# A change to a kernel

A Trainium2 kernel in raw Bass. Each change is traced through the code before it is run; then its result is given, and at the end why.

## The inputs

From the reference program:

~~~python
D_MODEL = 1024
BATCH = 1
SEQ = 256
DEPTH = 1
DEC_BATCH = 1
DEC_SEQ = 64
PAST_LEN = 512
CHUNK = 64
D_MIX = D_MODEL
GLA_HEADS = 4
GLA_WIDTH = D_MIX // 2
GLA_DV = GLA_WIDTH // GLA_HEADS
GLA_DK = GLA_DV // 2
GLA_KW = GLA_HEADS * GLA_DK
GATE_RANK = 16
GATE_TAU = 16.0
POOL_WIDTH = D_MIX - GLA_WIDTH
POOL_GROUPS = 4
POOL_GC = POOL_WIDTH // POOL_GROUPS
POOL_WINDOWS = (2, 4, 8, 16)
POOL_BUF = max(POOL_WINDOWS) - 1
SPLITS = (GLA_KW, 2 * GLA_KW, 2 * GLA_KW + GLA_WIDTH, 2 * GLA_KW + 2 * GLA_WIDTH,
          2 * GLA_KW + 2 * GLA_WIDTH + GATE_RANK)
D_IN = 2 * GLA_KW + 2 * GLA_WIDTH + GATE_RANK + POOL_WIDTH
N_MEM = 256
MEM_HEADS = 4
MEM_HD = D_MODEL // MEM_HEADS
N_EXPERTS = 32
TOP_K = 4
D_FF = D_MODEL
SWIGLU_ALPHA = 1.702
SWIGLU_LIMIT = 7.0
MOE_BLOCK = 128
EPS = 1e-6
kernel_name = "hymba_gla_pool_memxattn_moe_stream_step"
_drawn_inputs = setup_inputs
def setup_inputs(seed: int = 0) -> dict:
    key = jax.random.key(seed)
    ks = iter(jax.random.split(key, 40))
    f32 = jnp.float32
    def nrm(shape, s):
        return jax.random.normal(next(ks), shape, f32) * s
    def gain(n):
        return 1.0 + 0.05 * jax.random.normal(next(ks), (DEPTH, n), f32)
    return {
        "x_prompt": nrm((BATCH, SEQ, D_MODEL), 1.0),
        "x_sample": nrm((DEC_BATCH, DEC_SEQ, D_MODEL), 1.0),
        "mem_prompt": nrm((BATCH, N_MEM, D_MODEL), 1.0),
        "state_gla": nrm((DEPTH, DEC_BATCH, GLA_HEADS, GLA_DK, GLA_DV), 0.5),
        "state_pool": nrm((DEPTH, DEC_BATCH, POOL_BUF, POOL_WIDTH), 1.0),
        "cache_mem_k": nrm((DEPTH, DEC_BATCH, N_MEM, MEM_HEADS, MEM_HD), 1.0),
        "cache_mem_v": nrm((DEPTH, DEC_BATCH, N_MEM, MEM_HEADS, MEM_HD), 1.0),
        "norm_mix": gain(D_MODEL),
        "w_in": nrm((DEPTH, D_MODEL, D_IN), D_MODEL ** -0.5),
        "w_gate": nrm((DEPTH, GATE_RANK, GLA_KW), GATE_RANK ** -0.5),
        "b_gate": nrm((DEPTH, GLA_KW), 0.1),
        "gla_gain": gain(GLA_WIDTH),
        "pool_w": nrm((DEPTH, POOL_GROUPS, POOL_GC, POOL_GC), POOL_GC ** -0.5),
        "pool_scale": gain(POOL_WIDTH),
        "w_out": nrm((DEPTH, D_MIX, D_MODEL), D_MIX ** -0.5),
        "norm_mem_q": gain(D_MODEL),
        "norm_mem_kv": gain(D_MODEL),
        "w_mq": nrm((DEPTH, D_MODEL, D_MODEL), D_MODEL ** -0.5),
        "w_mk": nrm((DEPTH, D_MODEL, D_MODEL), D_MODEL ** -0.5),
        "w_mv": nrm((DEPTH, D_MODEL, D_MODEL), D_MODEL ** -0.5),
        "w_mo": nrm((DEPTH, D_MODEL, D_MODEL), D_MODEL ** -0.5),
        "norm_moe": gain(D_MODEL),
        "w_router": nrm((DEPTH, D_MODEL, N_EXPERTS), D_MODEL ** -0.5),
        "b_router": nrm((DEPTH, N_EXPERTS), 0.01),
        "w_up": nrm((DEPTH, N_EXPERTS, D_MODEL, 2 * D_FF), D_MODEL ** -0.5),
        "b_up": nrm((DEPTH, N_EXPERTS, 2 * D_FF), 0.01),
        "w_down": nrm((DEPTH, N_EXPERTS, D_FF, D_MODEL), D_FF ** -0.5),
        "b_down": nrm((DEPTH, N_EXPERTS, D_MODEL), 0.01),
        "norm_final": gain(D_MODEL)[0],
    }
def setup_inputs(seed=0):
    import zlib
    import numpy as np
    out = dict(_drawn_inputs(seed))
    spreads = {}
    factors = {'norm_mem_q': 2.783, 'b_up': 8.0, 'b_down': 8.0}
    for name, (base, spread) in spreads.items():
        noise = np.random.default_rng([zlib.crc32(name.encode()), seed]).standard_normal(out[name].shape)
        drawn = base * np.exp(spread * noise) if base else spread * noise
        out[name] = __import__('jax').numpy.asarray(drawn.astype(out[name].dtype))
    for name, factor in factors.items():
        out[name] = (out[name] * factor).astype(out[name].dtype)
    return out
~~~

## The kernel

This version passes the check below. Parts that the changes do not touch are left out, as marked.

~~~python
from contextlib import ExitStack, contextmanager
import concourse.bass as bass
from concourse import mybir
F32 = mybir.dt.float32
F32R = mybir.dt.float32r
I32 = mybir.dt.int32
ALU = mybir.AluOpType
ACT = mybir.ActivationFunctionType
AX = mybir.AxisListType
P = 128
D = 1024
KT = D // P
LP, LS = 256, 64
NT = LP + LS
TILES = [(0, 128), (128, 128), (256, 64)]
HEADS, DK, DV = 4, 64, 128
KW, GW = HEADS * DK, HEADS * DV
RANK = 16
CHUNK = 64
NCH = NT // CHUNK
POOL = 512
BUF = 15
UP_P, UP_S = BUF + LP, BUF + LS
UPAD = UP_P + UP_S
NMEM, AH, AHD = 256, 4, 256
E = 32
SLOTS = 64
NBLK = NT // SLOTS
EPS = 1e-6
O_ORDER = (2, 0, 1)
SAMPLE = 4
CHOSEN = 1024
LOWEST = -3.0e38
SCORES = (0, 2, SAMPLE, 1, 3)
COL = dict(q=0, k=KW, v=2 * KW, g=2 * KW + GW, r=2 * KW + 2 * GW, u=2 * KW + 2 * GW + RANK)
class Jobs:
    def __init__(self, table):
        self.job, self.order, count = {}, [], {"A": 0, "D": 0}
        for n, (name, last) in enumerate(table):
            count[last] += 1
            self.job[name] = (n, last, count[last])
            self.order.append((last, count[last]))
    def bank(self, name):
        return self.job[name][0] % 8
    def filled_at(self, name):
        return self.job[name][0] + 1
    def freed_at(self, name):
        return self.job[name][1:]
    def occupant_before(self, name):
        n = self.job[name][0]
        return self.order[n - 8] if n >= 8 else None
# ... lines 52 to 79 left out
def build(nc, a, o):
    J = Jobs(job_table())
    with ExitStack() as ctx:
        sems = {}
        def S(name):
            if name not in sems:
                sems[name] = ctx.enter_context(nc.semaphore(name))
            return sems[name]
        ps = ctx.enter_context(nc.psum_tensor("ps", [P, 8, 512], F32))
        REGIONS = (("A", 0, 16384), ("B", 16384, 16384), ("D", 32768, 8192), ("P", 40960, 12248))
        region = []
        for name, at, n in REGIONS:
            offset = -(-nc.sbuf_base // 32) * 32
            plain = ctx.enter_context(nc.sbuf_tensor("region" + name, [P, n], F32))
            region.append((at, n, plain, nc.alloc_sbuf_tensor_at("rounded" + name, [P, n], F32R, offset=offset)))
        def place(at, n, which):
            for start, size, *tensors in region:
                if start <= at < start + size:
                    assert at + n <= start + size
                    return tensors[which][:, at - start:at - start + n]
        def reg(at, n):
            return place(at, n, 0)
        def parts(at, n, k=KT):
            return place(at, n, 1).rearrange("p (k f) -> p k f", k=k)
# ... lines 104 to 109 left out
        def take(n):
            nonlocal c
            r = reg(c, n); c += n
            return r
# ... lines 114 to 145 left out
        gsum = small[:, 118:121]
        nover = small[:, 121:122]
        over_i = small[:, 122:123].bitcast(I32)
        sst = small[:, 123:129]
# ... lines 150 to 181 left out
        at = RA
        def takeA(n):
            nonlocal at
            r = reg(at, n); at += n
            return r
# ... lines 187 to 193 left out
        AT = takeA(1536).rearrange("p (i h t) -> p i h t", i=3, h=4)
# ... lines 195 to 220 left out
        def square_in(g):
            return (f"piece_in{g - 2}", 32) if g >= 8 else (f"wsq_in{g % 4}", 16 * (g // 4 + 1))
# ... lines 223 to 225 left out
        aoH, aoL = gxH, gxL
        Hm = reg(GX_at, 3072).rearrange("p (i d) -> p i d", i=3)
        acc = reg(GX_at + 3072, 3072).rearrange("p (i d) -> p i d", i=3)
        x_at = GX_at + 6144
        U = reg(XT_at, 1024)
        XG = U[:, 0:512]
# ... lines 232 to 237 left out
        YH = [place(YH_at, 512, 1), place(x_at, 512, 1)]
        Y, YL = reg(x_at + 512, 1024), place(x_at + 512, 1024, 1)
        OH = reg(OH_at, 384).rearrange("p (i s) -> p i s", i=3)
        GT = place(GT_at, NT, 1)
# ... lines 242 to 257 left out
        def took(eng, name):
            eng.wait_ge(filled, J.filled_at(name))
        def has(eng, name):
            last, n = J.freed_at(name)
            eng.wait_ge(freed[last], n)
# ... lines 263 to 269 left out
        def high(act, part, whole):
            return act.activation(part, whole, ACT.Copy)
        def low(dve, part, whole, upper):
            return dve.tensor_tensor(part, whole, upper.bitcast(F32), ALU.subtract)
        def product3(pe, out, lhs, rhs, start, stop):
            (lh, ll), (rh, rl) = lhs, rhs
            for n, (l_, r_) in enumerate(((lh, rl), (ll, rh), (lh, rh))):
                ins = pe.matmul(out, l_, r_, start=start and n == 0, stop=stop and n == 2)
            return ins
        def score_col(j):
            return 8 if j == SAMPLE else 4 * (j // 2) + 2 * (j % 2)
        def sample_rows(x):
            return x[:, :, LP:NT].rearrange("p (b g) l -> p b g l", b=2)
        def bank(name, n=512, rows=P):
            return ps[0:rows, J.bank(name), 0:n]
        PAIRS = E // 2
        FIRST_IN_ORDER = E - 4
        LAST_DOWN = ((0, 0, 4), (0, 4, 4), (1, 0, 2), (1, 2, 2), (1, 4, 2), (1, 6, 2))
        def up_src(e):
            src = a["w_up"]
            src = src[bass.ds(e, 1)] if not isinstance(e, int) else src[e:e + 1]
            return src.rearrange("a p k f -> p (a k) f")
        def down_src(e):
            src = a["w_down"]
            src = src[bass.ds(e, 1)] if not isinstance(e, int) else src[e:e + 1]
            return src.rearrange("a p k f -> p (a k) f")
        def over_experts(eng, one):
            one(0, 0, 0, True, False)
            one(1, 1, 0, False, False)
            with eng.Fori(1, PAIRS - 2) as i:
                for h in range(2):
                    one(i * 2 + h, h, i, False, False)
            one(E - 4, 0, PAIRS - 2, False, False)
            one(E - 3, 1, PAIRS - 2, False, False)
            one(E - 2, 0, PAIRS - 1, False, False)
            one(E - 1, 1, PAIRS - 1, False, True)
        @contextmanager
        def overflowing(eng):
            eng.wait_ge(S("overflow"), 1)
            with eng.If(eng.value_load(over_i[0:1, 0:1], min_val=0, max_val=1) > 0):
                yield
        def block_counts(e, b):
            n = b - 1
            return E + e * (NBLK - 1) + n, n % 2, PAIRS + e * ((NBLK - 1) // 2) + n // 2
        def moe_sync(sp):
            def down_in_order(e, c_):
                sp.wait_ge(S("down_done"), e * 2 - 1 + c_)
                sp.dma_start(wdn[:, 4 * c_:4 * c_ + 4, :], down_src(e)[:, 4 * c_:4 * c_ + 4, :]
                             ).then_inc(S(f"down_in{c_}"), 16)
            def one(e, h, pair, first, last):
                if isinstance(e, int) and e == E - 1:
                    sp.wait_ge(S("up_done"), (E - 1) * 4)
                    for c_, (f, k0, nk) in enumerate(LAST_DOWN):
                        sp.dma_start(wlast[:, f, k0:k0 + nk, :], a["w_down_last"][:, f, k0:k0 + nk, :]
                                     ).then_inc(S(f"piece_in{c_}"), 16)
                    return
                if isinstance(e, int) and e >= FIRST_IN_ORDER:
                    for c_ in range(2):
                        down_in_order(e, c_)
                if isinstance(e, int) and e + 2 >= E:
                    return
                for c_ in range(4):
                    sp.wait_ge(S("up_done"), e * 4 + c_ + 1)
                    sp.dma_start((upA, upB)[h][:, 2 * c_:2 * c_ + 2, :], up_src(e + 2)[:, 2 * c_:2 * c_ + 2, :]
                                 ).then_inc(S(f"up{'AB'[h]}_in{c_}"), 16)
            over_experts(sp, one)
            with overflowing(sp):
                sp.wait_ge(S("down_done"), E * 2)
                with sp.Fori(0, E) as e:
                    for c_ in range(4):
                        sp.wait_ge(S("up_done"), (E + e * (NBLK - 1)) * 4)
                        sp.dma_start(upA[:, 2 * c_:2 * c_ + 2, :], up_src(e)[:, 2 * c_:2 * c_ + 2, :]
                                     ).then_inc(S(f"upA_in{c_}"), 16)
                    sp.wait_ge(S("down_done"), (E + e * (NBLK - 1)) * 2)
                    for c_ in range(2):
                        sp.dma_start(wdn[:, 4 * c_:4 * c_ + 4, :], down_src(e)[:, 4 * c_:4 * c_ + 4, :]
                                     ).then_inc(S(f"down_in{c_}"), 16)
                sp.wait_ge(S("up_done"), E * NBLK * 4)
            for i, (t0, n) in enumerate(TILES):
                sp.wait_ge(S("y_left"), i + 1)
                sp.wait_ge(S("y_right"), i + 1)
                dst = o["y_p"][0, t0:t0 + n, :] if i < 2 else o["y_s"][0]
                sp.dma_start(dst, acc[0:n, i, :]).then_inc(S("y_out"), 16)
            sp.wait_ge(S("y_out"), 48)
            sp.wait_ge(S("k_out"), 16)
            sp.wait_ge(S("v_out"), 16)
            sp.wait_ge(S("states_out"), 32)
            sp.wait_ge(S("hist_out"), 32)
        def gather(pe, at_bank, h):
            for i, (t0, n) in enumerate(TILES):
                for hd in range(2):
                    ins = pe.matmul(ps[64 * hd:64 * hd + 64, at_bank, :], OH[0:n, i, SLOTS * h:SLOTS * h + SLOTS],
                                    Hm[0:n, i, 512 * hd:512 * hd + 512], start=(i == 0), stop=(i == 2))
            return ins
        def gather_part(pe, i, f):
            n = TILES[i][1]
            for hd in range(2):
                ins = pe.matmul(ps[64 * hd:64 * hd + 64, 7 - f, 256 * f:256 * f + 256], OH[0:n, i, 0:SLOTS],
                                Hm[0:n, i, 512 * hd + 256 * f:512 * hd + 256 * f + 256], start=(i == 0), stop=(i == 2))
            return ins
        def gather_turn(pe, at_bank, quarters=range(4)):
            for q in quarters:
                ins = pe.transpose(ps[:, at_bank, 128 * q:128 * q + 128], XG[:, 128 * q:128 * q + 128], ident[:, :])
            return ins
        def slots_turn(pe, at_bank, e, ne):
            for i, (t0, n) in enumerate(TILES):
                pe.transpose(ps[:, at_bank, t0:t0 + n], OH[0:n, i, :], ident[0:n, 0:n])
            for i in range(3):
                g = Gm[:, i, e:e + ne] if isinstance(e, int) else Gm[:, i, bass.ds(e, ne)]
                ins = pe.matmul(ps[:, at_bank, NT:NT + ne], OH[:, i, :], g, start=(i == 0), stop=(i == 2))
            return ins
        def up_product(pe, w, k0, nk):
            for k in range(k0, k0 + nk):
                for n_ in range(2):
                    for half in range(2):
                        ins = pe.matmul(ps[64 * half:64 * half + 64, n_, :], XTe[:, k % 4, k // 4, :],
                                        w[:, k, 1024 * half + 512 * n_:1024 * half + 512 * n_ + 512],
                                        start=(k == 0), stop=(k == KT - 1))
            return ins
        def up_turn(pe, f0, nf):
            for f in range(f0, f0 + nf):
                ins = pe.transpose(ps[:, 2 + f // 4, 128 * (f % 4):128 * (f % 4) + 128], U[:, 128 * f:128 * f + 128],
                                   ident[:, :])
            return ins
        def down_product(pe, w, k0, nk, rows=lin, at_bank=6):
            for k in range(k0, k0 + nk):
                for n_ in range(2):
                    ins = pe.matmul(ps[64 * n_:64 * n_ + 64, at_bank, :], rows[:, k, :],
                                    w[:, k, 512 * n_:512 * n_ + 512], start=(k == 0), stop=(k == KT - 1))
            return ins
        def combine(pe, i, at_bank=4):
            t0, n = TILES[i]
            for n_ in range(2):
                pe.matmul(ps[0:n, at_bank + n_, :], GT[:, t0:t0 + n], YL[:, 512 * n_:512 * n_ + 512], start=True, stop=False)
                ins = pe.matmul(ps[0:n, at_bank + n_, :], GT[:, t0:t0 + n], YH[n_], start=False, stop=True)
            return ins
        def down_bias(pe, i):
            t0, n = TILES[i]
            for n_ in range(2):
                ins = pe.matmul(ps[0:n, 4 + n_, :], gate_stack[:, t0:t0 + n], bias_stack[:, 512 * n_:512 * n_ + 512],
                                start=True, stop=True)
            return ins
        def moe_tensor(pe):
            has(pe, "x2_7")
            pe.wait_ge(S("first_slots"), 1)
            for i in range(3):
                pe.wait_ge(S("Hm"), i + 1)
                ins = gather_part(pe, i, 0)
                if i == 2:
                    ins.then_inc(S("first_half"), 1)
                ins = gather_part(pe, i, 1)
            ins.then_inc(S("gathered"), 1)
            pe.wait_ge(S("first_half"), 2)
            gather_turn(pe, 7, (0, 1)).then_inc(S("first_half"), 1)
            pe.wait_ge(S("gather_read"), 1)
            gather_turn(pe, 6, (2, 3)).then_inc(S("gather_turned"), 1)
            has(pe, "rank")
            def down(e, c_):
                pe.wait_ge(S(f"down_in{c_}"), (e + 1) * 16)
                down_product(pe, wdn, 4 * c_, 4).then_inc(S("down_done"), 1)
            def turn(e):
                pe.wait_ge(S("up_read"), e + 1)
                up_turn(pe, 0, KT).then_inc(S("up_turned"), 1)
            def gates_turn():
                pe.wait_ge(S("gates"), 3)
                for i, (t0, n) in enumerate(TILES):
                    ins = pe.transpose(ps[0:96, 4, t0:t0 + n], gpad[0:n, i, :], ident[0:n, 0:n])
                ins.then_inc(S("gates_turned"), 1)
            def up(e, h, pair, c_):
                pe.wait_ge(S(f"up{'AB'[h]}_in{c_}"), (pair + 1) * 16)
                up_product(pe, (upA, upB)[h], 2 * c_, 2).then_inc(S("up_done"), 1)
            def expert_0():
                pe.wait_ge(S("first_half"), 4)
                up(0, 0, 0, 0)
                pe.wait_ge(S("tokens_in"), 1)
                up(0, 0, 0, 1)
                pe.wait_ge(S("slots"), 1)
                gather(pe, 7, 1).then_inc(S("gathered"), 1)
                up(0, 0, 0, 2)
                pe.wait_ge(S("gather_read"), 2)
                gather_turn(pe, 7).then_inc(S("gather_turned"), 1)
                up(0, 0, 0, 3)
            def expert_1():
                pe.wait_ge(S("tokens_in"), 2)
                pe.wait_ge(S("up_read"), 1)
                up(1, 1, 0, 0)
                turn(0)
                gates_turn()
                pe.wait_ge(S("Gm"), 3)
                slots_turn(pe, 7, 0, 2).then_inc(S("slots_turned"), 1)
                for c_ in range(1, 4):
                    up(1, 1, 0, c_)
                    if c_ == 1:
                        pe.wait_ge(S("bias_low"), 2)
                    else:
                        pe.wait_ge(S("combined"), c_ - 1)
                    down_bias(pe, c_ - 1).then_inc(S("combine"), 1)
                pe.wait_ge(S("slots"), 2)
                pe.wait_ge(S("slots_read"), 1)
                gather(pe, 7, 0).then_inc(S("gathered"), 1)
                pe.wait_ge(S("act"), 1)
                down(0, 0)
                pe.wait_ge(S("gather_read"), 3)
                gather_turn(pe, 7).then_inc(S("gather_turned"), 1)
                down(0, 1)
                turn(1)
            def one(e, h, pair, first, last):
                if isinstance(e, int) and e < 2:
                    return (expert_0, expert_1)[e]()
                pe.wait_ge(S("tokens_in"), e + 1)
                if h == 1:
                    slots_turn(pe, 7, e - 1, 2).then_inc(S("slots_turned"), 1)
                pe.wait_ge(S("up_read"), e)
                for c_ in range(4):
                    up(e, h, pair, c_)
                    if h == 1 and c_ < 3:
                        if c_ == 0:
                            pe.wait_ge(S("y_read"), e - 1)
                        pe.wait_ge(S("combined"), pair * 3 + c_)
                        combine(pe, c_).then_inc(S("combine"), 1)
                if last:
                    turn(e)
                else:
                    if h == 1:
                        pe.wait_ge(S("slots"), pair + 2)
                        pe.wait_ge(S("slots_read"), pair + 1)
                    gather(pe, 7, 1 - h).then_inc(S("gathered"), 1)
                pe.wait_ge(S("act"), e)
                pe.wait_ge(S("y_read"), e - 1)
                down(e - 1, 0)
                if not last:
                    pe.wait_ge(S("gather_read"), e + 2)
                    gather_turn(pe, 7).then_inc(S("gather_turned"), 1)
                down(e - 1, 1)
                if not last:
                    turn(e)
            over_experts(pe, one)
            pe.wait_ge(S("act"), E)
            pe.wait_ge(S("slots_read"), PAIRS)
            def last_pieces(c0, c1):
                for c_ in range(c0, c1):
                    pe.wait_ge(S(f"piece_in{c_}"), 32)
                    f, k0, nk = LAST_DOWN[c_]
                    for k in range(k0, k0 + nk):
                        for q in range(2):
                            ins = pe.matmul(ps[64 * q:64 * q + 64, 7 - f, 0:256], lin_last[:, k, :],
                                            wlast[:, f, k, 256 * q:256 * q + 256], start=(k == 0), stop=(k == KT - 1))
                return ins
            def combine_half(f, signal):
                for i, (t0, n) in enumerate(TILES):
                    b = ps[0:n, 4 - 2 * i + f, :]
                    pe.matmul(b, GT[:, t0:t0 + n], YH[f], start=True, stop=False)
                    pe.matmul(b, GT[:, t0:t0 + n], YL[:, 512 * f:512 * f + 512], start=False, stop=True
                              ).then_inc(S(signal), 1)
# ... lines 524 to 560 left out
        def moe_act(act):
            def slots_read(pair, upper, last=False):
                for half in range(2):
                    col = NT + (upper if half else 0)
                    act.activation(gate_col[64 * half:64 * half + 64, :], ps[64 * half:64 * half + 64, 7, col:col + 1],
                                   ACT.Copy).then_inc(S("gate_col"), 1)
                if last:
                    act.activation(gate_low, ps[64:128, 7, NT + 1:NT + 2], ACT.Copy).then_inc(S("gate_low"), 1)
                act.activation(GT[:, :], ps[:, 7, 0:NT], ACT.Copy).then_inc(S("slots_read"), 1)
                act.wait_ge(S("gate_col"), pair * 2 + 2)
            def rows_read(n, h, copied):
                r = slice(64 * h, 64 * h + 64)
                for n_ in range(2):
                    act.activation(Y[r, 512 * n_:512 * n_ + 512], ps[64 * n_:64 * n_ + 64, 6, :], ACT.Copy
                                   ).then_inc(S("y_whole"), 1)
                for n_ in range(2):
                    act.wait_ge(S("y_whole"), copied + n_ + 1)
                    act.activation(YH[n_][r, :], Y[r, 512 * n_:512 * n_ + 512], ACT.Copy, scale=gate_col[r, :]
                                   ).then_inc(S("y_high"), 1)
            act.wait_ge(S("first_half"), 1)
            act.activation(XG[:, 0:256], ps[:, 7, 0:256], ACT.Copy).then_inc(S("first_half"), 1)
            act.wait_ge(S("gathered"), 1)
            act.activation(XG[:, 256:512], ps[:, 6, 256:512], ACT.Copy).then_inc(S("gather_read"), 1)
            act.wait_ge(S("top"), 1)
            act.wait_ge(S("moe_zero"), 1)
            for i, (t0, n) in enumerate(TILES):
                act.activation(gpad[0:n, i, 64:96], logit[0:n, i, 0:E], ACT.Exp, bias=nt1[0:n, i:i + 1],
# ... lines 588 to 614 left out
                    def load_down(c_):
                        act.dma_start(wdn[:, 4 * c_:4 * c_ + 4, :], down_src(e)[:, 4 * c_:4 * c_ + 4, :]
                                      ).then_inc(S(f"down_in{c_}"), 16)
# ... lines 618 to 633 left out
            def rows_high(f):
                act.wait_ge(S("down_done"), (E - 1) * 2 + f + 1)
                for q, gate in enumerate((gate_low, gate_col[64:P, :])):
                    ins = act.activation(YH[f][64:P, 256 * q:256 * q + 256], ps[64 * q:64 * q + 64, 7 - f, 0:256], ACT.Copy,
                                         scale=gate)
                ins.then_inc(S("y_high"), 1)
            def squares(i, f):
                n = TILES[i][1]
                return act.activation(scratch[0:n, f, i, :], acc[0:n, i, 512 * f:512 * f + 512], ACT.Square,
                                      accum_out=ss2[0:n, 3 * f + i:3 * f + i + 1])
# ... lines 644 to 670 left out
            def root(i):
                n = TILES[i][1]
                act.wait_ge(S("ssq3"), 4 + i)
                act.activation(rs2[0:n, i:i + 1], ss2[0:n, 3 + i:4 + i], ACT.Sqrt, bias=sst[0:n, i:i + 1],
                               scale=1.0 / D).then_inc(S("root"), 1)
            def scaled(i):
                n = TILES[i][1]
                act.wait_ge(S("rstd"), 7 + i)
                act.activation(acc[0:n, i, 0:512], gained[0:n, i, :], ACT.Copy, scale=rs2[0:n, i:i + 1]).then_inc(S("y_left"), 1)
# ... lines 680 to 691 left out
        def moe_dve(dve):
            def slots(halves, signals=(None, "slots"), rank=rankx):
                for h, (e, block) in enumerate(halves):
                    for i in range(3):
                        r = rank[:, i, e:e + 1] if isinstance(e, int) else rank[:, i, bass.ds(e, 1)]
                        ins = dve.tensor_scalar(OH[:, i, SLOTS * h:SLOTS * h + SLOTS], iota[:, 0:SLOTS],
                                                float(SLOTS * block + CHOSEN), r, ALU.add, ALU.is_equal)
                    if signals[h]:
                        ins.then_inc(S(signals[h]), 1)
            def swiglu(e, n, down_done, lin=lin):
                u = ps[:, 2:4, :].rearrange("p b (k s) -> p (b k) s", s=P)
                be = bupT[:, e, :] if isinstance(e, int) else bupT[:, bass.ds(e, 1), :].rearrange("p e f -> p (e f)")
                dve.tensor_tensor(glu, u[:, :, 0:SLOTS], be[:, 0:8].unsqueeze(2).broadcast_to([P, KT, SLOTS]),
                                  ALU.add).then_inc(S("glu"), 1)
                if down_done is not None:
                    dve.wait_ge(S("down_done"), down_done * 2)
                dve.tensor_tensor(lin, u[:, :, SLOTS:P], be[:, 8:16].unsqueeze(2).broadcast_to([P, KT, SLOTS]),
                                  ALU.add).then_inc(S("lin"), 1)
                dve.wait_ge(S("glu"), n * 2 + 1)
# ... lines 711 to 716 left out
            def swiglu_end(n, lin=lin):
                dve.wait_ge(S("lin"), n * 3 + 3)
                dve.wait_ge(S("sigmoid"), n + 1)
                dve.tensor_tensor(lin, lin, sg, ALU.mult).then_inc(S("act"), 1)
            def rows_low(n, h):
                r = slice(64 * h, 64 * h + 64)
                for n_ in range(2):
                    c0 = 512 * n_
                    dve.wait_ge(S("y_high"), n * 2 + n_ + 1)
                    ins = dve.scalar_tensor_tensor(YL[r, c0:c0 + 512], Y[r, c0:c0 + 512], gate_col[r, :], YH[n_][r, :].bitcast(F32),
                                                   ALU.mult, ALU.subtract)
                ins.then_inc(S("y_read"), 1)
            def tokens(q0=0, q1=4, at_bank=7):
                g = g_moe.rearrange("p (h q) -> p q h", h=2)[:, q0:q1].unsqueeze(3).broadcast_to([P, q1 - q0, 2, SLOTS])
                return dve.tensor_tensor(XTe[:, q0:q1], ps[:, at_bank, 128 * q0:128 * q1].rearrange("p (q h s) -> p q h s", h=2, s=SLOTS), g,
                                         ALU.mult)
            rank = bank("rank", 96).rearrange("p (i e) -> p i e", i=3)
# ... lines 734 to 736 left out
            dve.tensor_scalar(nt1[:, :], top8[:, :, 0], -1.0, None, ALU.mult).then_inc(S("top"), 1)
            dve.tensor_reduce(nover, rankx.rearrange("p i e -> p (i e)"), AX.X, ALU.max).then_inc(S("rank_max"), 1)
            dve.wait_ge(S("first_half"), 3)
            tokens(0, 2).then_inc(S("first_half"), 1)
            dve.wait_ge(S("gather_turned"), 1)
            tokens(2, 4, 6).then_inc(S("tokens_in"), 1)
# ... lines 743 to 756 left out
            for i, (t0, n) in enumerate(TILES):
                dve.tensor_copy(gpad[0:n, i, :].rearrange("p (g e) -> p g e", g=3),
                                Gm[0:n, i, :].unsqueeze(1).broadcast_to([n, 3, E])).then_inc(S("gates"), 1)
            dve.wait_ge(S("nover"), 1)
            dve.tensor_scalar(over_i, small[:, 131:132], float(CHOSEN + SLOTS) - 0.5, None, ALU.is_gt).then_inc(S("overflow"), 1)
            def add_rows(pair, i):
                n = TILES[i][1]
                dve.wait_ge(S("combine"), pair * 3 + i + 1)
                dve.tensor_tensor(acc[0:n, i, :], ps[0:n, 4:6, :].rearrange("p b f -> p (b f)"), acc[0:n, i, :],
                                  ALU.add).then_inc(S("combined"), 1)
# ... lines 767 to 797 left out
            def last_low(f, signal):
                dve.wait_ge(S("y_high"), (E - 1) * 2 + f + 1)
                for q in range(2):
                    cols = slice(256 * q, 256 * q + 256)
                    ins = dve.scalar_tensor_tensor(YL[64:P, 512 * f + 256 * q:512 * f + 256 * q + 256],
                                                   ps[64 * q:64 * q + 64, 7 - f, 0:256], gate_col[64:P, :],
                                                   YH[f][64:P, cols].bitcast(F32), ALU.mult, ALU.subtract)
                ins.then_inc(S(signal), 1)
            def add_half(f, combine, before, signal):
                for i, (t0, n) in enumerate(TILES):
                    cols = slice(512 * f, 512 * f + 512)
                    dve.wait_ge(S(combine), before + i + 1)
                    dve.tensor_tensor(acc[0:n, i, cols], ps[0:n, 4 - 2 * i + f, :], acc[0:n, i, cols],
                                      ALU.add).then_inc(S(signal), 1)
            def gain(i):
                n = TILES[i][1]
                return dve.tensor_tensor(gained[0:n, i, :], acc[0:n, i, 0:512], nfinal[0:n, 0:512], ALU.mult)
            def mean_left():
                return dve.tensor_scalar(sst[:, 0:3], ss2[:, 0:3], 1.0 / D, EPS, ALU.mult, ALU.add)
# ... lines 817 to 858 left out
            def load(dst, src, name):
                sp.dma_start(dst, src).then_inc(S(name), 16)
# ... lines 861 to 867 left out
            def load_wmv(i):
                load(wmv[:, 2 * i:2 * i + 2, :], a["w_mv"][:, 2 * i:2 * i + 2, :], f"piece_in{i + 6}")
# ... lines 870 to 889 left out
            def load_square(g):
                w = a[("w_out", "w_mq", "w_mo")[g // 4]]
                load(wsq[g], w[g % 4], square_in(g)[0])
            def load_up0(i):
                load(upA[:, 2 * i:2 * i + 2, :], up_src(0)[:, 2 * i:2 * i + 2, :], f"upA_in{i}")
            def load_up1(i):
                load(upB[:, 2 * i:2 * i + 2, :], up_src(1)[:, 2 * i:2 * i + 2, :], f"upB_in{i}")
            def load_down0(i):
                load(wdn[:, 4 * i:4 * i + 4, :], down_src(0)[:, 4 * i:4 * i + 4, :], f"down_in{i}")
            def behind(name):
                sp.wait_ge(filled, J.filled_at(name))
# ... lines 901 to 935 left out
        def _(pool):
# ... lines 937 to 951 left out
            pool.affine_select(out=below[:, :], in_=below[:, :], compare_op=ALU.is_ge, fill=0.0, base=0,
                               pattern=[[1, P]], channel_multiplier=-1).then_inc(S("const2"), 1)
            pool.iota(iota[:, :].bitcast(I32), [[0, 2], [1, SLOTS]], 0, 0).then_inc(S("const2"), 1)
            pool.memset(col32, 32.0).then_inc(S("const2"), 1)
            pool.memset(col_eps, EPS).then_inc(S("const2"), 1)
            pool.memset(rT[:, :], 1.0).then_inc(S("rT_ones"), 1)
            pool.memset(upad[:, :, 0:BUF], 0.0)
            pool.dma_start(wr, a["w_router"][0].rearrange("(k p) e -> p k e", p=P)).then_inc(S("router_in"), 16)
            pool.dma_start(brout, a["b_router"].broadcast_to([P, E])).then_inc(S("router_in"), 16)
            pool.dma_start(prev, a["prevT"]).then_inc(S("prev_in"), 16)
            has(pool, "K3")
            pool.dma_start(o["mem_k"][0, 0].rearrange("(i p) h d -> p i (h d)", p=P), Kp[:, :, :]).then_inc(S("k_out"), 16)
            has(pool, "V3")
            pool.dma_start(o["mem_v"][0, 0].rearrange("(i p) h d -> p i (h d)", p=P), Vp[:, :, :]).then_inc(S("v_out"), 16)
            pool.dma_start(Sbuf[4], a["state_gla"][0, 0].rearrange("(r h) d e -> (h d) r e", r=2)).then_inc(S("s0_in"), 16)
            has(pool, "v2")
            for z in (qdz, klz, AT):
                pool.memset(z, 0.0).then_inc(S("gla_zero"), 1)
            has(pool, "u3")
            for g in range(4):
                w = 2 << g
                pool.memset(invn[:, g, :], 1.0 / w).then_inc(S("invn"), 1)
            pool.wait_ge(S("invn"), 4)
            n = 4
            for g in range(4):
                for t in range((2 << g) - 1):
                    pool.memset(invn[:, g, t:t + 1], 1.0 / (t + 1)).then_inc(S("invn"), 1)
                    n += 1
            pool.wait_ge(S("prev_copied"), 1)
            src, steps = upad, 0
            for j in range(4):
                dst = (s_a, s_b)[j % 2]
                if j:
                    pool.wait_ge(S("window"), steps)
                off = 1 << j
                pool.tensor_tensor(dst[:, j:4, off:UPAD], src[:, j:4, off:UPAD], src[:, j:4, 0:UPAD - off],
                                   ALU.add).then_inc(S("window"), 1)
                steps += 1
                if j == 0:
                    pool.tensor_copy(dst[:, :, 0:off], src[:, :, 0:off]).then_inc(S("window"), 1)
                    steps += 1
                elif j < 3:
                    pool.tensor_copy(dst[:, j:4, 0:off], src[:, j:4, 0:off]).then_inc(S("window"), 1)
                    steps += 1
                src = dst
            pool.wait_ge(S("invn"), n)
            pool.wait_ge(S("window"), steps)
            k = 0
            for g in range(4):
                sg_ = (s_a, s_b)[g % 2]
                for t0, n0, u0 in ((0, LP, BUF), (LP, LS, UP_P + BUF)):
                    pool.tensor_tensor(sg_[:, g, u0:u0 + n0], sg_[:, g, u0:u0 + n0], invn[:, g, t0:t0 + n0],
                                       ALU.mult).then_inc(S("mean"), 1)
                    k += 1
                    pool.wait_ge(S("mean"), k)
                    pool.tensor_tensor(invn[:, g, t0:t0 + n0], sg_[:, g, u0:u0 + n0], upad[:, g, u0:u0 + n0],
                                       ALU.subtract).then_inc(S("pool_diff"), 1)
            has(pool, "ds4")
            pool.wait_ge(S("state"), 4)
            pool.dma_start(o["gla_p"][0, 0].rearrange("(r h) d e -> (h d) r e", r=2), Sbuf[3]).then_inc(S("states_out"), 16)
            pool.dma_start(o["gla_s"][0, 0].rearrange("(r h) d e -> (h d) r e", r=2), Sbuf[5]).then_inc(S("states_out"), 16)
            pool.wait_ge(S("hist_copied"), 2)
            for i, name in enumerate(("pool_p", "pool_s")):
                pool.dma_start(o[name], hist[:, i]).then_inc(S("hist_out"), 16)
            pool.wait_ge(filled, J.filled_at("mo0"))
            pool.wait_ge(S("k_out"), 16)
            pool.memset(gpad[:, :, :], 0.0).then_inc(S("moe_zero"), 1)
            pool.memset(logit, LOWEST).then_inc(S("moe_zero"), 1)
            pool.memset(marked, LOWEST).then_inc(S("moe_zero"), 1)
            pool.dma_start(bdrow, a["b_down"][0]).then_inc(S("bdown_in"), 16)
            pool.wait_ge(filled, J.filled_at("rpart"))
            for r in (0, 32):
                pool.dma_start(Y[r:r + 32, :], a["b_down"][0]).then_inc(S("bdown_in"), 16)
            pool.wait_ge(S("rank_max"), 1)
            pool.partition_all_reduce(small[:, 131:132], nover, P, bass.bass_isa.ReduceOp.max).then_inc(S("nover"), 1)
            pool.wait_ge(S("up_done"), (E - 1) * 4 + 2)
            pool.dma_start(nrow, a["norm_final"].rearrange("(a d) -> a d", a=1)).then_inc(S("nf_in"), 16)
            pool.wait_ge(S("nf_in"), 16)
            pool.partition_broadcast(nfinal, nrow, channels=P).then_inc(S("nf_spread"), 1)
        @block.scalar
        def _(act):
            def free(ins, name):
                assert J.freed_at(name) == ("A", free.n + 1), name
                free.n += 1
                ins.then_inc(freed["A"], 1)
            free.n = 0
            act.dma_start(vec, a["vec"]).then_inc(S("vec_in"), 16)
            act.wait_ge(S("vec_in"), 16)
            def high_mem(k):
                act.activation(memH[:, k, :], memT[:, k, :], ACT.Copy, scale=g_memkv[:, k:k + 1]).then_inc(S("memH"), 1)
            def high_memory(w, wH, what, chunks):
                for i in chunks:
                    act.wait_ge(S(f"piece_in{i + 6}"), 16)
                    high(act, wH[:, 2 * i:2 * i + 2, :], w[:, 2 * i:2 * i + 2, :]).then_inc(S(f"w{what}H"), 1)
            act.wait_ge(S("memT_in0"), 16)
            high_mem(1)
            for k in range(1, 4):
                act.wait_ge(S(f"piece_in{k}"), 16)
                high(act, wmkH[:, k, :], wmk[:, k, :]).then_inc(S("wmkH"), 1)
                if k == 1:
                    act.wait_ge(S("memT_in1"), 16)
                high_mem(k + 1)
            for i in (2, 3):
                act.wait_ge(S(f"piece_in{i + 2}"), 16)
                high(act, wmkH[:, 2 * i:2 * i + 2, :], wmk[:, 2 * i:2 * i + 2, :]).then_inc(S("wmkH"), 1)
                for k in ((5, 6, 7) if i == 2 else ()):
                    high_mem(k)
            high_mem(0)
            act.wait_ge(S("const0"), 5)
            high_memory(wmv, wmvH, "mv", (0, 1))
            act.wait_ge(S("mem_in"), 16)
            for i in range(2):
                if i:
                    act.wait_ge(S("ssq_mem"), i)
                act.activation(catT.rearrange("p k t -> p (k t)")[:, 0:D], mem[:, i, :], ACT.Square,
                               accum_out=ssm[:, i:i + 1]).then_inc(S("ssq_mem"), 1)
            high_memory(wmv, wmvH, "mv", (2, 3))
            act.wait_ge(S("xT_in"), 16)
            act.wait_ge(S("ssq_mem"), 2)
            for k in range(KT):
                act.activation(gxH[:, k, :], xT[:, k, :], ACT.Copy, scale=g_mix[:, k:k + 1]).then_inc(S("gx"), 1)
            act.wait_ge(S("x_in"), 32)
            for i, (t0, n) in enumerate(TILES):
                if i:
                    act.wait_ge(S("ssq_x"), i)
                act.activation(catT.rearrange("p k t -> p (k t)")[0:n, 1024:1024 + D], xtok[0:n, i, :], ACT.Square,
                               accum_out=ssx[0:n, i:i + 1]).then_inc(S("ssq_x"), 1)
            act.wait_ge(S("meansq"), 1)
            act.activation(sst[:, 0:5], sst[:, 0:5], ACT.Sqrt).then_inc(S("root"), 1)
            act.wait_ge(S("rstd"), 1)
            for i in range(4):
                took(act, f"K{i}")
                if i == 0:
                    act.wait_ge(S("ssq_x"), 3)
                free(act.activation(Kp[:, i // 2, 512 * (i % 2):512 * (i % 2) + 512], bank(f"K{i}"), ACT.Copy,
                                    scale=rsm[:, i // 2:i // 2 + 1]), f"K{i}")
            for i in range(4):
                took(act, f"V{i}")
                free(act.activation(Vp[:, i // 2, 512 * (i % 2):512 * (i % 2) + 512], bank(f"V{i}"), ACT.Copy,
                                    scale=rsm[:, i // 2:i // 2 + 1]), f"V{i}")
            def high_in(name):
                for j, n in enumerate(split_at[name]):
                    _, w, wH, _, rows, cols = split[n - 1]
                    if name == "u":
                        took(act, ("q0", "q1", "k0", "k1")[j])
                    high(act, wH[:, rows, cols], w[:, rows, cols]).then_inc(S("w_inH"), 1)
# ... lines 1098 to 1152 left out
            def high_square(g, rows=KT):
                name, count = square_in(g)
                act.wait_ge(S(name), count)
                if g >= 4:
                    took(act, sq_behind[g])
                high(act, wsqH[g][:, 0:rows], wsq[g][:, 0:rows]).then_inc(S("wsqH"), 1)
            high_square(0, 4)
            high_square(1, 4)
            def high_cat(k, name):
                has(act, name)
                high(act, catH[:, k, :], catT[:, k, :]).then_inc(S("catH"), 1)
# ... lines 1164 to 1194 left out
            def high_rows(h):
                took(act, f"PV{h}")
                act.activation(aoH[:, 2 * h:2 * h + 2, 0:LP], bank(f"PV{h}").rearrange("p (d l) -> p d l", d=2),
                               ACT.Copy).then_inc(S("aoH"), 1)
# ... lines 1199 to 1206 left out
            def tokens2(j):
                took(act, f"x2_{j}")
                b = bank(f"x2_{j}", 384).rearrange("p (i f) -> p i f", i=3)
                f = slice(128 * j, 128 * j + 128)
                act.activation(acc[:, 0:2, f], b[:, 0:2, :], ACT.Copy)
                free(act.activation(acc[0:64, 2, f], b[0:64, 2, :], ACT.Copy), f"x2_{j}")
# ... lines 1213 to 1232 left out
            for i, (t0, n) in enumerate(TILES):
                has(act, "x2_7")
                act.activation(Hm[0:n, i, :], acc[0:n, i, :], ACT.Copy, scale=rs2[0:n, i:i + 1]).then_inc(S("Hm"), 1)
            moe_act(act)
        @block.vector
        def _(dve):
            def free(ins, name):
                assert J.freed_at(name) == ("D", free.n + 1), (name, free.n)
                free.n += 1
                ins.then_inc(freed["D"], 1)
# ... lines 1243 to 1246 left out
            def low_mem(k, n):
                dve.wait_ge(S("memH"), n)
                dve.scalar_tensor_tensor(memL[:, k, :], memT[:, k, :], g_memkv[:, k:k + 1], memH[:, k, :].bitcast(F32),
                                         ALU.mult, ALU.subtract).then_inc(S("memL"), 1)
            def low_memory(w, wH, wL, what, i, n):
                dve.wait_ge(S(f"w{what}H"), n)
                low(dve, wL[:, 2 * i:2 * i + 2, :], w[:, 2 * i:2 * i + 2, :], wH[:, 2 * i:2 * i + 2, :]).then_inc(S(f"w{what}L"), 1)
# ... lines 1254 to 1278 left out
            def low_mix(k):
                dve.wait_ge(S("gx"), k + 1)
                dve.scalar_tensor_tensor(mixL[:, k, :], xT[:, k, :], g_mix[:, k:k + 1], gxH[:, k, :].bitcast(F32),
                                         ALU.mult, ALU.subtract).then_inc(S("gxL"), 1)
            def low_in(name, j):
                n = split_at[name][j]
                dve.wait_ge(S("w_inH"), n)
                _, w, wH, wL, rows, cols = split[n - 1]
                low(dve, wL[:, rows, cols], w[:, rows, cols], wH[:, rows, cols]).then_inc(S("w_inL"), 1)
# ... lines 1288 to 1376 left out
            def rows_out(i):
                n = TILES[i][1]
                took(dve, f"o{i}")
                free(dve.tensor_copy(otok[0:n, i, :], bank(f"o{i}", 512, n)), f"o{i}")
# ... lines 1381 to 1396 left out
            def low_square(g, rows=KT):
                dve.wait_ge(S("wsqH"), g + 1)
                low(dve, wsqL[g][:, 0:rows], wsq[g][:, 0:rows], wsqH[g][:, 0:rows]).then_inc(S("wsqL"), 1)
            def low_cat(k, n):
                dve.wait_ge(S("catH"), n)
                low(dve, catL[:, k, :], catT[:, k, :], catH[:, k, :]).then_inc(S("catL"), 1)
# ... lines 1403 to 1424 left out
            def low_queries(k):
                dve.wait_ge(S("gx1"), 2 * k + 1)
                dve.scalar_tensor_tensor(gxL[:, k, :], xT[:, k, :], g_memq[:, k:k + 1], gxH[:, k, :].bitcast(F32),
                                         ALU.mult, ALU.subtract).then_inc(S("gx1L"), 1)
            def add_square(k):
                dve.wait_ge(S("gx1"), 2 * k + 2)
                if k > 1:
                    dve.wait_ge(S("sqsum1"), k - 1)
                dve.tensor_tensor(sq1[:, 0, :], sq1[:, 0, :], sq1[:, k, :], ALU.add).then_inc(S("sqsum1"), 1)
# ... lines 1434 to 1458 left out
            def normalise(m):
                j = SCORES[m]
                has(dve, f"s{j}")
                c0 = score_col(j)
                dve.reciprocal(rinv[:, c0:c0 + 2], rs[:, c0:c0 + 2]).then_inc(S("probs"), 1)
                dve.wait_ge(S("probs"), 3 * m + 1)
                for h2 in range(2):
                    v_ = probs_s[:, h2, :] if j == SAMPLE else probs_p[:, j // 2, 2 * (j % 2) + h2, :]
                    dve.tensor_scalar(v_, v_, rinv[:, c0 + h2:c0 + h2 + 1], None, ALU.mult).then_inc(S("probs"), 1)
# ... lines 1468 to 1478 left out
            def turned(h):
                took(dve, f"PT{h}")
                dst = PTs.rearrange("p h i b l -> p (h i b l)") if h == 4 else PTp[:, h, :, :].rearrange("p i l -> p (i l)")
                free(dve.tensor_copy(dst, bank(f"PT{h}")), f"PT{h}")
            def low_rows(h, n):
                dve.wait_ge(S("aoH"), n)
                free(dve.tensor_tensor(aoL[:, 2 * h:2 * h + 2, 0:LP],
                                       bank(f"PV{h}").rearrange("p (d l) -> p d l", d=2), aoH[:, 2 * h:2 * h + 2, 0:LP].bitcast(F32),
                                       ALU.subtract), f"PV{h}")
# ... lines 1488 to 1509 left out
            def sum_square(k):
                dve.wait_ge(S("sq2"), k + 1)
                if k > 1:
                    dve.wait_ge(S("sqsum2"), k - 1)
                dve.tensor_tensor(sq2_sum, sq2_sum, sq2[:, k % 3, :], ALU.add).then_inc(S("sqsum2"), 1)
# ... lines 1515 to 1525 left out
            dve.wait_ge(S("rstd"), 6)
            dve.wait_ge(S("moe_zero"), 3)
            for i, (t0, n) in enumerate(TILES):
                ins = dve.scalar_tensor_tensor(logit[0:n, i, 0:E], router[0:n, i, 0:E],
# ... lines 1530 to 1545 left out
            def begin(name):
                before = J.occupant_before(name)
                if before:
                    pe.wait_ge(freed[before[0]], before[1])
            def end(ins):
                ins.then_inc(filled, 1)
            def turn(name, pieces):
                begin(name)
                for c0, src, rows, cols in pieces:
                    ins = pe.transpose(ps[0:cols, J.bank(name), c0:c0 + rows], src, ident[0:rows, 0:rows])
                end(ins)
# ... lines 1557 to 1597 left out
            def project3(name, part, cols, rows=P):
                wH, wL = {"qk": (qkH, qkL), "u": (uH, uL), "g": (gH, gL)}[part]
                begin(name)
                for k in range(KT):
                    ins = product3(pe, bank(name, NT, rows), (wH[:, k, cols], wL[:, k, cols]), (gxH[:, k, :], mixL[:, k, :]),
                                   k == 0, k == KT - 1)
                end(ins)
# ... lines 1605 to 1698 left out
            def square(name, k, g, x, js, start=None, stop=KT - 1):
                for j in js:
                    cols = slice(128 * (k % 2), 128 * (k % 2) + 128)
                    ins = product3(pe, bank(f"{name}{k}", NT), (wsqH[g][:, j, cols], wsqL[g][:, j, cols]),
                                   (x[0][:, j, :], x[1][:, j, :]), j == start, j == stop)
                return ins
            has(pe, "pool3")
            def pool_rows(k):
                if k % 2 == 0:
                    pe.wait_ge(S(f"wsq_in{k // 2}"), 16)
                begin(f"out{k}")
                for j in range(4, 8):
                    ins = pe.matmul(bank(f"out{k}", NT), wsq[k // 2][:, j, 128 * (k % 2):128 * (k % 2) + 128],
                                    catT[:, j, :], start=(j == 4), stop=False)
                return ins
# ... lines 1714 to 1766 left out
            def turn_probs(h):
                turn(f"PT{h}", [(256 * i + 128 * l, probs_p[:, l, h, 128 * i:128 * i + 128], P, P)
                                for i in range(2) for l in range(2)])
            def values(h):
                begin(f"PV{h}")
                has(pe, f"PT{h}")
                for d_ in range(2):
                    for i in range(2):
                        c0 = 256 * h + 128 * d_
                        ins = pe.matmul(bank(f"PV{h}")[:, 256 * d_:256 * d_ + 256], Vp[:, i, c0:c0 + 128], PTp[:, h, i, :],
                                        start=(i == 0), stop=(i == 1))
                end(ins)
# ... lines 1779 to 1802 left out
            def tokens2(j):
                has(pe, f"mo{j}")
                begin(f"x2_{j}")
                for i, (t0, n) in enumerate(TILES):
                    ins = pe.transpose(ps[0:n, J.bank(f"x2_{j}"), 128 * i:128 * i + 128], xT[:, j, t0:t0 + n], ident[:, :])
                end(ins)
# ... lines 1809 to 1847 left out
            def keep_busy(count):
                for _ in range(count):
                    pe.matmul(ps[:, 2, 0:P], ident, ident, start=True, stop=True)
# ... lines 1851 to 1863 left out
IN = ["x_prompt", "x_sample", "mem_prompt", "state_gla", "state_pool", "cache_mem_k", "cache_mem_v", "norm_mix",
      "w_in", "w_gate", "b_gate", "gla_gain", "pool_w", "pool_scale", "w_out", "norm_mem_q", "norm_mem_kv", "w_mq",
      "w_mk", "w_mv", "w_mo", "norm_moe", "w_router", "b_router", "w_up", "b_up", "w_down", "b_down", "norm_final"]
OUT = [("y_p", (1, LP, D)), ("y_s", (1, LS, D)), ("gla_p", (1, 1, HEADS, DK, DV)), ("pool_p", (P, 4, BUF)),
       ("mem_k", (1, 1, NMEM, AH, AHD)), ("mem_v", (1, 1, NMEM, AH, AHD)), ("gla_s", (1, 1, HEADS, DK, DV)),
       ("pool_s", (P, 4, BUF))]
PLAIN = ["x_prompt", "x_sample", "mem_prompt", "state_gla", "cache_mem_v", "pool_w", "w_router", "b_router",
         "b_down", "norm_final"]
def kernel(**inputs):
# ... lines 1873 to 1878 left out
    def columns(v):
        return v.reshape(-1, P).T
    def rows_in(w):
        return w.reshape(KT, P, -1).transpose(1, 0, 2)
    def in_quarters(w):
        return w[0].reshape(KT, P, 4, 256).transpose(2, 1, 0, 3)
# ... lines 1885 to 1909 left out
    for name, v in placed.items():
        v = np.ascontiguousarray(v)
        arrays[f"in_{name}"] = v
        a[name] = nc.dram_tensor(f"in_{name}", v.shape, mybir.dt.from_np(v.dtype), kind="ExternalInput").ap()
    for name, shape in OUT:
        o[name] = nc.dram_tensor(f"out_{name}", shape, F32, kind="ExternalOutput").ap()
# ... lines 1916 to 1922 left out
~~~

## The check

Each version is built for the chip and then run in the instruction-level simulator with its race detector on. The run must end, and the outputs must be finite and agree with the reference within bounds. A version can fail by a data race, a semaphore race, a deadlock, NaN or inf, wrong values, a read of memory that it has not written, or a refusal by the build. The simulator fills memory that was never written with NaN and refuses most reads of bytes that still belong to an earlier tile.

## Change 1, to the kernel above

~~~diff
--- before.py
+++ after.py
@@ -356,10 +356,10 @@
             sp.wait_ge(S("states_out"), 32)
             sp.wait_ge(S("hist_out"), 32)
         def gather(pe, at_bank, h):
-            for i, (t0, n) in enumerate(TILES):
+            for i in range(3):
                 for hd in range(2):
-                    ins = pe.matmul(ps[64 * hd:64 * hd + 64, at_bank, :], OH[0:n, i, SLOTS * h:SLOTS * h + SLOTS],
-                                    Hm[0:n, i, 512 * hd:512 * hd + 512], start=(i == 0), stop=(i == 2))
+                    ins = pe.matmul(ps[64 * hd:64 * hd + 64, at_bank, :], OH[:, i, SLOTS * h:SLOTS * h + SLOTS],
+                                    Hm[:, i, 512 * hd:512 * hd + 512], start=(i == 0), stop=(i == 2))
             return ins
         def gather_part(pe, i, f):
             n = TILES[i][1]
@@ -444,6 +444,7 @@
                 pe.wait_ge(S("tokens_in"), 1)
                 up(0, 0, 0, 1)
                 pe.wait_ge(S("slots"), 1)
+                pe.wait_ge(S("moe_zero"), 4)
                 gather(pe, 7, 1).then_inc(S("gathered"), 1)
                 up(0, 0, 0, 2)
                 pe.wait_ge(S("gather_read"), 2)
@@ -1024,6 +1025,10 @@
                 pool.dma_start(Y[r:r + 32, :], a["b_down"][0]).then_inc(S("bdown_in"), 16)
             pool.wait_ge(S("rank_max"), 1)
             pool.partition_all_reduce(small[:, 131:132], nover, P, bass.bass_isa.ReduceOp.max).then_inc(S("nover"), 1)
+            pool.wait_ge(S("nover"), 1)
+            pool.wait_ge(S("first_half"), 4)
+            pool.memset(Hm[64:P, 2, :], 0.0).then_inc(S("moe_zero"), 1)
+            pool.wait_ge(S("moe_zero"), 4)
             pool.wait_ge(S("up_done"), (E - 1) * 4 + 2)
             pool.dma_start(nrow, a["norm_final"].rearrange("(a d) -> a d", a=1)).then_inc(S("nf_in"), 16)
             pool.wait_ge(S("nf_in"), 16)
~~~

### Trace

1. The diff, hunk by hunk.
- `gather`: for tile 2, both operands grow from 64 rows to 128: `OH[:, 2, ...]` and `Hm[:, 2, ...]`. The output bank, `start` and `stop` are unchanged.
- `expert_0`: PE gains `pe.wait_ge(S("moe_zero"), 4)` before the first full `gather`.
- Pool: after `partition_all_reduce` come waits on `nover` 1 and `first_half` 4, a memset of `Hm[64:P, 2, :]` with a fourth `moe_zero` increment, and a wait on it. The `up_done` wait follows.

2. Is the wider matmul legal? Tiles 0 and 1 already run with K=128 into the same `ps[64*hd:64*hd+64, at_bank, :]`; tile 2 now has that shape. Both operands start at partition 0, N=512 fp32 fills one bank, and `start=(i == 0)` still opens each half. The two halves occupy different quadrants. Nothing is refused here.

3. Are OH rows 64..127 of tile 2 written before the read? `slots` writes `OH[:, i, SLOTS*h:...]` on all 128 partitions for i = 0, 1, 2, and signals from i = 2. `slots_turn` already reads `OH[:, i, :]` at full height. The `is_equal` result is 0 or 1, so it is finite. Whether a padding token ever matches a slot is immaterial if its Hm row is 0: 1 × 0 = 0.

4. Are Hm rows 64..127 of tile 2 written first? ACT writes only `Hm[0:n, i, :]`, with n=64 for i=2. The new memset supplies the other rows: partitions 64..127, 1024 columns, SBUF, fp32, a form Pool supports. `gather_part`, which runs before the memset, keeps `0:n`. The first full read is in `expert_0`, behind `moe_zero` 4. Increments before it: gpad, logit, marked = 3; the memset gives 4. PE therefore cannot pass on the old three. Later `gather` calls, including any in the overflow part, follow on the same PE queue.

5. Can the memset overwrite live older data? Hm starts at `GX_at`, where gxH (aoH) lay. Tile 2 covers columns 2048..3071 of that area. Pool waits for `first_half` 4. Its chain is PE 1 after `Hm` 3, ACT 2, PE 3, DVE 4. PE reaches 1 only after `has(pe, "x2_7")`, with the `mo` products earlier on its queue, and MATMULs complete in issue order. The ACT Hm writes have themselves completed by `Hm` 3. ACT's `aoH` and DVE's `aoL` writes fed those products. The memset is ordered behind all printed users, and its rows are disjoint from ACT's rows 0..63.

6. Does a cycle arise? Pool needs `nover` 1, from its own reduce, which needs `rank_max`. DVE issues `rank_max` before waiting for `first_half` 3. PE posts 3 before `expert_0`, and DVE then posts 4. PE itself waits for 4 at the head of `expert_0`. None of these needs the first full gather. Pool's earlier waits, `rpart` filled and `k_out`, concern earlier phases. After the memset Pool waits for its own 4, then for `up_done` = 31*4+2 = 126, which PE can reach. No cycle.

7. Can the reused `moe_zero` satisfy an older wait wrongly? ACT waits for 1 and DVE for 3. DVE's wait stands before `rank_max`, so increment 4 comes after it. ACT's wait for 1 is at a low threshold; the new increment is issued only after the first three and follows `nover`, so it cannot stand in for a missing one. `nover` and `first_half` receive only extra waiters and no new increments.

8. Is OH protected from the next `slots` rewrite? The widened rows are read by the same matmuls, and `gathered` rides on the last of them; MATMUL completion is in order. The DVE waits around those rewrites are partly left out, but the release signal covers the added rows as well.

9. Do the zeros survive? Printed later writes, among them those to acc (from `GX_at + 3072`), Y, YH and U, are none of them inside Hm's 3072 columns. `nfinal`, `scratch`, `gained` and the bias stack are placed in omitted lines. Nothing printed puts them in this padding while gathers still run. `moe_act`, `moe_tensor` and `one` are also partly omitted.

10. Weighing. The riskiest access is PE's first read of `Hm[64:P, 2, :]`; `pe.wait_ge(S("moe_zero"), 4)` closes it, and `first_half` 4 orders the memset after the older data. The padding contributes exact zeros to the sums. The forecast is a pass, with a remaining doubt over omitted placements.

Verdict before the run: it passes the check (chance of passing: 88 in 100).

### Result

The version passed the check. It also gave the right result on a Trainium2 chip.

## Why change 1 passed

A near version failed with a data race:

~~~text
RaceCondition: Serialization hazard (Pool instruction with Q7 core 0 writing SBUF partitions 64-79 then Pool instruction with Q7 core 4 writing SBUF partitions 64-79): the earlier instruction is Pool instruction #94 and engine Pool is only synchronized with Pool instructions through #90 when the current instruction issues; two Q7 cores both reading, or both writing, the same 16 SBUF partitions at the same time can corrupt data and hang the Pool engine (seen on trn2 hardware). Make the Pool engine wait for the earlier instruction's completion before it issues the current one.
Earlier instruction:
[cut]
~~~

From that version to this one:

~~~diff
--- before.py
+++ after.py
@@ -1024,8 +1024,10 @@
             for r in (0, 32):
                 pool.dma_start(Y[r:r + 32, :], a["b_down"][0]).then_inc(S("bdown_in"), 16)
+            pool.wait_ge(S("rank_max"), 1)
+            pool.partition_all_reduce(small[:, 131:132], nover, P, bass.bass_isa.ReduceOp.max).then_inc(S("nover"), 1)
+            pool.wait_ge(S("nover"), 1)
             pool.wait_ge(S("first_half"), 4)
             pool.memset(Hm[64:P, 2, :], 0.0).then_inc(S("moe_zero"), 1)
-            pool.wait_ge(S("rank_max"), 1)
-            pool.partition_all_reduce(small[:, 131:132], nover, P, bass.bass_isa.ReduceOp.max).then_inc(S("nover"), 1)
+            pool.wait_ge(S("moe_zero"), 4)
             pool.wait_ge(S("up_done"), (E - 1) * 4 + 2)
             pool.dma_start(nrow, a["norm_final"].rearrange("(a d) -> a d", a=1)).then_inc(S("nf_in"), 16)
~~~

The easiest place to break was the new memset's neighbours on Pool, not the padding data. `pool.memset(Hm[64:P, 2, :], 0.0)` starts at partition 64, so its Q7 core 0 writes partitions 64-79. A Pool instruction starting at partition 0, such as `partition_all_reduce(small[:, 131:132], ...)` or `partition_broadcast(nfinal, ...)`, writes those partitions with core 4. The message states the rule: the engine must wait for the earlier instruction's completion. The Trainium skill's GPSIMD page agrees that consecutive Pool instructions are no barrier between cores.

The passing version puts the reduce first and then `pool.wait_ge(S("nover"), 1)`, so core 4's write is complete before the memset issues. `pool.wait_ge(S("moe_zero"), 4)` completes the memset before the later Pool work.

The near version issued the memset and then the reduce with only `rank_max` between them. DVE posts that semaphore, and it says nothing about the memset. Its message, core 0 then core 4 on 64-79, fits the memset as #94 and likely the reduce as the second. Different columns do not help, since the rule is by partition group.

For the data, PE's `pe.wait_ge(S("moe_zero"), 4)` holds the first full `gather` until rows 64 to 127 are zero, and `first_half` 4 holds the memset behind the older products.

The trace in hindsight. Steps 4 and 5 carry the forecast for the data: the zeros precede the first full read, and the memset follows the older users. The main risk was missed. Step 6 takes Pool's waits on `nover` and `moe_zero` only as possible links of a cycle, and no step asks which Q7 cores write partitions 64-79 in the memset and its neighbours. Step 10 therefore names a lesser risk. Step 9 rested on left-out placements, `YH_at` and `XT_at` among them, and step 8 on DVE waits partly left out. The passing run settles both doubts for the simulator, and the chip run gave the right result.

To carry over. When a Pool instruction starting at a partition other than 0 is added, map its Q7 cores from that start and check that a completion wait or an explicit drain separates it from the Pool instructions before and after where another core reads the same 16 partitions that it reads, or writes the same 16 that it writes, even in different columns.
